# A change to a kernel

A Trainium2 kernel in raw Bass. Each change is traced through the code before it is run; then its result is given, and at the end why.

## The inputs

From the reference program:

~~~python
D_MODEL = 1024
BATCH = 1
SEQ = 256
DEPTH = 2
N_META = 16
N_A_LAYERS = DEPTH // 2
N_B_LAYERS = DEPTH - N_A_LAYERS
N_HEADS = 8
HEAD_DIM = D_MODEL // N_HEADS
N_KV_HEADS = 2
GROUP = N_HEADS // N_KV_HEADS
ROPE_THETA = 500000.0
IDX_HEADS = 4
IDX_DIM = 64
INDEX_TOPK = 256
Q_BLOCK = 128
PEER_HEADS = 8
PEER_QUERY_DIM = 256
PEER_HALF = PEER_QUERY_DIM // 2
N_KEYS = 128
N_EXPERTS = N_KEYS * N_KEYS
PEER_TOPK = 16
PEER_CHUNK = 128
RMS_EPS = 1e-6
A_Q = N_HEADS * HEAD_DIM
A_K = N_KV_HEADS * HEAD_DIM
A_V = N_KV_HEADS * HEAD_DIM
A_QI = IDX_HEADS * IDX_DIM
A_KI = IDX_DIM
A_WI = IDX_HEADS
A_COLS = A_Q + A_K + A_V + A_QI + A_KI + A_WI
A_SPLITS = [A_Q, A_Q + A_K, A_Q + A_K + A_V, A_Q + A_K + A_V + A_QI, A_Q + A_K + A_V + A_QI + A_KI]
kernel_name = "yoco_dsa_stickbreak_peer_meta"
_drawn_inputs = setup_inputs
def setup_inputs(seed: int = 0) -> dict:
    key = jax.random.key(seed)
    ks = jax.random.split(key, 20)
    f32 = jnp.float32
    hd = N_HEADS * HEAD_DIM
    def nrm(k, shape, scale):
        return jax.random.normal(k, shape, f32) * scale
    def gain(k, shape):
        return 1.0 + 0.02 * jax.random.normal(k, shape, f32)
    return {
        "x": nrm(ks[0], (BATCH, SEQ, D_MODEL), 1.0),
        "meta_tokens": nrm(ks[1], (N_META, D_MODEL), 1.0),
        "a_norm": gain(ks[2], (N_A_LAYERS, D_MODEL)),
        "a_w_in": nrm(ks[3], (N_A_LAYERS, D_MODEL, A_COLS), D_MODEL ** -0.5),
        "a_q_norm": gain(ks[4], (N_A_LAYERS, HEAD_DIM)),
        "a_k_norm": gain(ks[5], (N_A_LAYERS, HEAD_DIM)),
        "a_w_o": nrm(ks[6], (N_A_LAYERS, hd, D_MODEL), hd ** -0.5),
        "kv_norm": gain(ks[7], (D_MODEL,)),
        "kv_w": nrm(ks[8], (D_MODEL, 2 * N_KV_HEADS * HEAD_DIM), D_MODEL ** -0.5),
        "b_norm": gain(ks[9], (N_B_LAYERS, D_MODEL)),
        "b_w_q": nrm(ks[10], (N_B_LAYERS, D_MODEL, hd), D_MODEL ** -0.5),
        "b_w_o": nrm(ks[11], (N_B_LAYERS, hd, D_MODEL), hd ** -0.5),
        "ffn_norm": gain(ks[12], (DEPTH, D_MODEL)),
        "peer_w_q": nrm(ks[13], (DEPTH, D_MODEL, PEER_HEADS * PEER_QUERY_DIM), D_MODEL ** -0.5),
        "peer_subkeys": nrm(ks[14], (DEPTH, 2, N_KEYS, PEER_HALF), PEER_HALF ** -0.5),
        "peer_u": nrm(ks[15], (DEPTH, N_EXPERTS, D_MODEL), D_MODEL ** -0.5),
        "peer_v": nrm(ks[16], (DEPTH, N_EXPERTS, D_MODEL), 0.1),
    }
def setup_inputs(seed=0):
    import zlib
    import numpy as np
    out = dict(_drawn_inputs(seed))
    spreads = {}
    factors = {'a_q_norm': 8.0, 'a_k_norm': 8.0, 'kv_norm': 4.544, 'b_norm': 8.0, 'ffn_norm': 5.525}
    for name, (base, spread) in spreads.items():
        noise = np.random.default_rng([zlib.crc32(name.encode()), seed]).standard_normal(out[name].shape)
        drawn = base * np.exp(spread * noise) if base else spread * noise
        out[name] = __import__('jax').numpy.asarray(drawn.astype(out[name].dtype))
    for name, factor in factors.items():
        out[name] = (out[name] * factor).astype(out[name].dtype)
    return out
~~~

## The kernel

This version passes the check below. Parts that the changes do not touch are left out, as marked.

~~~python
from contextlib import ExitStack
import concourse.bass as bass
from concourse import mybir
F32 = mybir.dt.float32
U32 = mybir.dt.uint32
ALU = mybir.AluOpType
ACT = mybir.ActivationFunctionType
AX = mybir.AxisListType
P = 128
D = 1024
KC = D // P
META = 16
TILES = 3
NT = [META, P, P]
OFF = [0, META, META + P]
T = META + 2 * P
KEYS = [META, META + P, T]
HEADS = 8
KV = 2
GROUP = HEADS // KV
IDX_HEADS = 4
TOPK = 64
Q_COLS = HEADS * 128
A_COLS = 1860
# ... lines 25 to 29 left out
IDX_SCALE = 1.0 / 16.0
# ... lines 31 to 35 left out
WB = 6
RING = 8
LAG = 13
TAIL = (9, 11, 13, 15)
XC = META + P
class Chain:
    def __init__(self, eng, sem):
        self.eng, self.sem, self.n = eng, sem, 0
# ... lines 44 to 48 left out
    def do(self, ins):
        self.mark(ins)
        self.need()
def build(nc, x, meta, a_norm, a_w_in, a_q_norm, a_k_norm, a_w_o, kv_norm, kv_w, b_norm, b_w_q, b_w_o,
# ... lines 53 to 55 left out
    with ExitStack() as ctx:
        def sb(name, cols, dt=F32, rows=P):
            return ctx.enter_context(nc.sbuf_tensor(name, [rows, cols], dt))
        def sem(name):
            return ctx.enter_context(nc.semaphore(name))
        bank = ctx.enter_context(nc.psum_tensor("banks", [P, 8, 512], F32))
        arena = sb("arena", 16 * D)
        ring = arena[:, :].rearrange("p (k d) -> p k d", d=D)
        w_r = arena[:, 0:KC * (A_COLS - Q_COLS)].rearrange("p (c n) -> p c n", n=A_COLS - Q_COLS)
        w_q = arena[:, 8 * D:8 * D + KC * Q_COLS].rearrange("p (c n) -> p c n", n=Q_COLS)
        wb_t = sb("weight_blocks", WB * D)
        wb = wb_t[:, :].rearrange("p (s c n) -> p s c n", s=WB, n=512)
        hx_t = sb("residual", TILES * D)
        hx = hx_t[:, :].rearrange("p (i d) -> p i d", d=D)
        x1_t = sb("x_norm_T", KC * XC)
        xT = x1_t[:, :].rearrange("p (c n) -> p c n", n=XC)
        x2_t = sb("kv_norm_T", KC * XC)
        xT2 = x2_t[:, :].rearrange("p (c n) -> p c n", n=XC)
# ... lines 74 to 77 left out
        s_t = sb("scores", 9 * 2 * P)
        S0 = s_t[:, :].rearrange("p (h k) -> p h k", k=2 * P)
        xr_t = sb("x_rows", TILES * D)
        XR = xr_t[:, :].rearrange("p (i d) -> p i d", d=D)
        dg_t = sb("diagonals", 16 * P)
        DG = dg_t[:, :].rearrange("p (k m) -> p k m", m=P)
        l_t = sb("logits", GROUP * T)
        L = l_t[:, :].rearrange("p (h k) -> p h k", k=T)
        re_t = sb("index_scores_and_softplus", 2 * GROUP * T)
        r_t, e_t = re_t[:, 0:GROUP * T], re_t[:, GROUP * T:2 * GROUP * T]
        E4 = e_t.rearrange("p (h k) -> p h k", k=T)
        SC, WK = e_t[:, 0:T], e_t[:, T:2 * T]
        R4 = r_t.rearrange("p (h k) -> p h k", k=T)
        C4 = R4
        q_t = [sb("q_T0", HEADS * META), sb("q_T1", HEADS * P), sb("q_T2", HEADS * P)]
        qT = [a[:, :].rearrange("p (h n) -> p h n", h=HEADS) for a in q_t]
        pt_t = sb("weights_T", 3 * 512)
        PT = pt_t[:, :].rearrange("p (j m) -> p j m", m=512)
        TMP = pt_t[:, 0:1280]
# ... lines 97 to 105 stand in the diff
        V = V_t[:, :].rearrange("p (i d) -> p i d", d=256)
        kT_t = sb("keys_T", KV * T)
        kT = kT_t[:, :].rearrange("p (g k) -> p g k", k=T)
        kiT = sb("index_keys_T", T)
        qi_t = [None, sb("index_queries_T1", 2 * P), sb("index_queries_T2", 2 * P)]
        qiT = [None] + [a[:, :].rearrange("p (a n) -> p a n", n=P) for a in qi_t[1:]]
        WI_t = sb("index_weights", TILES * IDX_HEADS)
        WI = WI_t[:, :].rearrange("p (i h) -> p i h", i=TILES)
# ... lines 114 to 118 left out
        qg = sb("q_gain", P)
        kg = sb("k_gain", P)
# ... lines 121 to 147 left out
        DOT = [sb(f"dots{p}", SEL) for p in range(2)]
# ... lines 149 to 155 left out
        hs = sb("head_sums", 40)
        red = sb("reductions", 24)
        m8 = sb("max8", 8)
# ... lines 159 to 167 stand in the diff
        s_const = sem("s_const")
        s_constp = sem("s_constp")
# ... lines 170 to 177 left out
        s_xT = sem("s_xT")
        s_proj = sem("s_proj")
        s_pj = sem("s_pj")
        s_pjd = sem("s_pjd")
        s_hms = sem("s_hms")
        s_hroot = sem("s_hroot")
# ... lines 184 to 189 stand in the diff
        s_logit = sem("s_logit")
        s_zread = sem("s_zread")
# ... lines 192 to 200 left out
        s_oT = sem("s_oT")
# ... lines 202 to 219 left out
        s_actc = sem("s_actc")
        NORM = {("a", 1): 0, ("a", 0): 1, ("a", 2): 2, ("f0", 1): 3, ("f0", 0): 4, ("f0", 2): 5,
# ... lines 222 to 233 stand in the diff
        for _l, _i in ((0, 1), (0, 2), (1, 1), (1, 2)):
            for _k, _m in ((("pq", 4),) if _l == 0 else (("kv", 2), ("bq", 2), ("pq", 4))):
# ... lines 236 to 238 left out
        for _l, _i, _n in ((0, 1, 4), (0, 2, 4), (0, 0, 1), (1, 1, 4), (1, 2, 4)):
# ... lines 240 to 255 stand in the diff
        def logits_at(l, i, g):
# ... lines 257 to 266 stand in the diff
        GROUPS = ([(0, 1, j) for j in range(8)] + [(0, 0, 0)] + [(0, 2, j) for j in range(8)] +
# ... lines 268 to 319 left out
        def _(sp):
            sp.dma_start(hx[:, 1, :], x[0, 0:P, :]).then_inc(s_x[1], 16)
            sp.dma_start(hx[:META, 0, :], meta).then_inc(s_x[0], 16)
            for n, g in enumerate((a_norm[0], kv_norm, b_norm[0], ffn_norm[0], ffn_norm[1])):
# ... lines 324 to 361 stand in the diff
            sp.wait_ge(s_out, 32)
        @block.gpsimd
        def _(pool):
# ... lines 365 to 384 left out
            pool.sem_inc(s_const, 1)
            def gather(table, ids, k, slot):
                pool.indirect_dma_start(
                    out=ring[:, slot, :], out_offset=None, in_=table,
                    in_offset=bass.IndirectOffsetOnAxis(ap=ids[:, k:k + 1], axis=0)).then_inc(s_ld[slot], 16)
# ... lines 390 to 398 stand in the diff
                if n == 0 and k == 0:
                    pool.wait_ge(s_proj, PARTS[0, "q"])
                if 16 * n + k >= RING:
                    pool.wait_ge(s_vused, 16 * n + k + 1 - RING)
# ... lines 403 to 409 left out
        def _(act):
            c = Chain(act, s_actc)
            A = act.activation
            def norm(kind, i):
# ... lines 414 to 422 left out
                else:
                    act.wait_ge(s_res, WO_CHUNK[0 if kind == "f0" else 1, i or 2] + 2)
                A(XH[:n, :], hx[:n, i, :], ACT.Square, accum_out=SSQ[:n, k:k + 1]).then_inc(s_ssq, 1)
                act.wait_ge(s_ms, k + 1)
                A(RT[:n, k:k + 1], MS[:n, k:k + 1], ACT.Sqrt).then_inc(s_root, 1)
                act.wait_ge(s_rstd, k + 1)
                A(XH[:n, :], hx[:n, i, :], ACT.Copy, scale=RS[:n, k:k + 1]).then_inc(s_xh, 1)
# ... lines 430 to 459 stand in the diff
                act.wait_ge(s_e1, u + 1)
                if l == 0:
                    z = logits_at(l, i, g)[:n, :, :keys]
                    A(z, z, ACT.Exp).then_inc(s_e2, 1)
                else:
                    c.do(A(E4[:n, :, :keys], E4[:n, :, :keys], ACT.Exp, scale=-1.0))
                    A(E4[:n, :, :keys], E4[:n, :, :keys], ACT.Ln, bias=1.0).then_inc(s_e2, 1)
            def soft_d(l, i, g):
                n, keys, u = NT[i], KEYS[i], 2 * ATT[l, i] + g
                act.wait_ge(s_e3, u - 6 + 1)
                A(L[:n, :, :keys], L[:n, :, :keys], ACT.Exp).then_inc(s_probb, 1)
            def turned(l, i, g):
                n, u = NT[i], 2 * ATT[l, i] + g
                act.wait_ge(s_PTp, u + 1)
                A(weights_at(l, i, g)[:n, i, :GROUP * n], bank[:n, turn_bank(l, i, g, i), :GROUP * n], ACT.Copy).then_inc(s_PT, 1)
            def pv(l, i, g):
                n, u = NT[i], 2 * ATT[l, i] + g
                act.wait_ge(s_pv, u + 1)
                A(oT[i][:, GROUP * g:GROUP * (g + 1), :],
                  bank[:, pv_bank(l, i, g), :GROUP * n].rearrange("p (h n) -> p h n", n=n), ACT.Copy).then_inc(s_oT, 1)
            def pq(l, i, m):
                if m % 4 < 3:
                    return
                q, e, se = m // 4, EVENTS[l, i, "pq", m // 4], SCORES[l, i, m // 4]
                w = XC if (l, i) == (0, 2) else P
                b = 2 + 2 * (e % 2)
                act.wait_ge(s_wbu, first_block(l, i, "pq") + m + 1)
                if se:
                    act.wait_ge(s_s, se - 1)
                src = bank[:, b:b + 2, 0:2 * w].rearrange("p b (m n) -> p b m n", n=w)
                if w == XC:
                    A(QM[:, :, :].rearrange("p c (h t) -> p h c t", t=META)[:, 2 * q:2 * q + 2], src[:, :, :, 0:META], ACT.Copy)
                A(QT[:, q % 2, :, 0:w].rearrange("p (b m) n -> p b m n", b=2), src, ACT.Copy).then_inc(s_ev, 1)
            def scores(l, i, q):
                se = SCORES[l, i, q]
                act.wait_ge(s_s, se + 1)
                if i == 0:
                    A(S0[:, 8, :], bank[:, 0, 0:2 * P], ACT.Copy).then_inc(s_S, 1)
                    return
                if (l, i) != (0, 1):
                    prev = {(0, 2): 0, (1, 1): 9, (1, 2): 17}[l, i]
                    act.wait_ge(s_ids, prev + 2 * q + 2)
                A(S0[:, 2 * q:2 * q + 2, :], bank[:, q % 2, :].rearrange("p (h k) -> p h k", h=2), ACT.Copy).then_inc(s_S, 1)
            def kv(i, m):
# ... lines 504 to 511 left out
                A(V[:, i, :], bank[:, 4, 0:256], ACT.Copy).then_inc(s_ev, 1)
            def bq(i, m):
# ... lines 514 to 516 left out
                act.wait_ge(s_wbu, first_block(1, i, "bq") + m + 1)
                A(qT[i][:, m - 3:m + 1, :], bank[:, 2 + 2 * (e % 2), :].rearrange("p (h n) -> p h n", n=P), ACT.Copy).then_inc(s_ev, 1)
# ... lines 519 to 542 stand in the diff
            def gelu(n, half):
                a = slice(8 * half, 8 * half + 8)
# ... lines 545 to 547 left out
                A(GL[:, a], DOT[n % 2][:, a], ACT.Gelu).then_inc(s_gelu, 1)
# ... lines 549 to 580 left out
        def _(dve):
# ... lines 582 to 593 left out
            def norm(kind, i):
                k, n = NORM[kind, i], NT[i]
                dve.wait_ge(s_ssq, k + 1)
                ts(MS[:n, k:k + 1], SSQ[:n, k:k + 1], 1.0 / D, EPS, ALU.mult, ALU.add).then_inc(s_ms, 1)
                dve.wait_ge(s_root, k + 1)
                inverse_root(RS[:n, k:k + 1], MS[:n, k:k + 1], RT[:n, k:k + 1], nt_[:n, 0:1]).then_inc(s_rstd, 1)
            def xt(kind, i):
# ... lines 601 to 608 left out
                for hf in range(2):
                    dve.wait_ge(s_xhT, 2 * k + hf + 1)
                    src = bank[:, 4 + hf, :4 * n].rearrange("p (c n) -> p c n", n=n)
                    for gain, dst in outs:
                        a = GAIN[gain] * 8 + 4 * hf
                        tt(dst[:, 4 * hf:4 * hf + 4, o:o + n], src,
                           gcol[:, a:a + 4].unsqueeze(2).broadcast_to([P, 4, n]), ALU.mult).then_inc(s_xT, 1)
            def xrow(l, i):
                n = NT[i]
                dve.wait_ge(s_grow, 16 * (l + 1))
                if i == 0:
                    dve.wait_ge(s_xr0, 1)
                    tt(XR[:, 0, :], bank[:, 0:2, :].rearrange("p b n -> p (b n)"), grow[:, :], ALU.mult).then_inc(s_xr, 1)
# ... lines 622 to 688 stand in the diff
            def select(i):
                n, keys = NT[i], KEYS[i]
                dve.wait_ge(s_relu, i)
# ... lines 692 to 695 left out
                for r in range(TOPK // 8):
                    src, dst = (SC, WK) if r % 2 == 0 else (WK, SC)
# ... lines 698 to 701 left out
            def turned(l, i, g):
                n, u = NT[i], 2 * ATT[l, i] + g
                if i:
                    dve.wait_ge(s_PTp, u + 1)
                    for j in range(i):
                        kn = NT[j]
                        ins = dve.tensor_copy(weights_at(l, i, g)[:kn, j, :GROUP * n], bank[:kn, turn_bank(l, i, g, j), :GROUP * n])
                    ins.then_inc(s_PTd, 1)
# ... lines 710 to 746 left out
            def soft_d(l, i, g):
                n, keys = NT[i], KEYS[i]
# ... lines 749 to 753 left out
            def res(l, i, m):
# ... lines 755 to 757 left out
                if (l, i) == (0, 2):
                    tt(hx[:META, 0, d], hx[:META, 0, d], bank[:META, 4, :], ALU.add)
                tt(hx[:, i, d], hx[:, i, d], bank[:, 3 + 2 * m, :], ALU.add).then_inc(s_res, 1)
# ... lines 761 to 792 stand in the diff
                if p:
# ... lines 794 to 885 left out
        def _(pe):
            mm = pe.matmul
            def put(dst, src):
                return pe.transpose(dst, src, ident[:src.shape[0], :src.shape[0]])
# ... lines 890 to 895 left out
            def xht(kind, i):
                k, n = NORM[kind, i], NT[i]
                pe.wait_ge(s_xh, k + 1)
                for hf in range(2):
                    if k:
                        pe.wait_ge(s_xT, XTC[k - 1])
                    for m in range(4):
# ... lines 903 to 966 stand in the diff
                for h in range(GROUP):
                    ins = mm(logit_banks(l, i, g)[:, h, :], qT[i][:, GROUP * g + h, :], kT[:, g, :keys], start=True, stop=True)
                ins.then_inc(s_logit, 1)
            def turn(l, i, g):
                n, u = NT[i], 2 * ATT[l, i] + g
                if l == 0:
                    pe.wait_ge(s_prob, u + 1)
                else:
                    pe.wait_ge(s_probb, u - 6 + 1)
                for j in range(i + 1):
                    for h in range(GROUP):
                        ins = put(bank[:, turn_bank(l, i, g, j), h * n:h * n + n],
                                  logits_at(l, i, g)[:n, h, OFF[j]:OFF[j] + P])
                ins.then_inc(s_PTp, 1)
            def pv(l, i, g):
                n, u = NT[i], 2 * ATT[l, i] + g
                pe.wait_ge(s_PT, u + 1)
                if i:
                    pe.wait_ge(s_PTd, PTD[l, i] + g + 1)
                for j in range(i + 1):
                    kn = NT[j]
# ... lines 988 to 1009 stand in the diff
                for k in range(2):
                    h = 2 * (m % 4) + k
                    ins = mm(bank[:, 3 + 2 * hf, :], oT[i][:, h, :], w[:, k, :], start=h == 0, stop=h == HEADS - 1)
                    if (l, i) == (0, 2):
                        ins = mm(bank[:META, 4, :], oT[0][:, h, :], w[:, k, :], start=h == 0, stop=h == HEADS - 1)
                ins.then_inc(s_wbu, 1)
# ... lines 1016 to 1018 left out
            def pq(l, i, m):
# ... lines 1020 to 1032 left out
            def scores(l, i, q):
                se = SCORES[l, i, q]
                if se:
                    pe.wait_ge(s_S, se)
                pe.wait_ge(s_ev, EVENTS[l, i or 2, "pq", q if i else 3] + 1)
                for k in range(4 if i else 2):
                    qs = QM[:, k, :] if i == 0 else QT[:, q % 2, k, :][:, META:XC] if (l, i) == (0, 2) else QT[:, q % 2, k, 0:P]
                    ins = mm(bank[:, q % 2, P * k:P * k + P], qs, skT[:, 2 * l + k % 2, :], start=True, stop=True)
                ins.then_inc(s_s, 1)
# ... lines 1042 to 1063 left out
            def bq(i, m):
# ... lines 1065 to 1067 left out
                for k in range(2):
                    cc = 2 * (m % 4) + k
                    for h in range(4):
                        ins = mm(bank[:, to, P * h:P * h + P], ws[:, k, P * h:P * h + P], xT[:, cc, META:META + P],
                                 start=cc == 0 and h == 0, stop=cc == KC - 1, skip_group_check=True)
                ins.then_inc(s_wbu, 1)
            gap = {"xhT": xht, "qkT": qk_t, "logits": logits, "turn": turn, "pv": pv, "wo": wo,
# ... lines 1075 to 1117 stand in the diff
                pe.wait_ge(s_ld[slot], 16 * (2 * n + k // RING + 1))
                first = k == 0 and (n == 0 or n - 1 in ENDS)
# ... lines 1120 to 1133 left out
    cols = []
# ... lines 1135 to 1138 left out
    return np.ascontiguousarray(np.concatenate(cols, axis=1).astype(np.float32))
# ... lines 1140 to 1154 left out
~~~

## The check

Each version is built for the chip and then run in the instruction-level simulator with its race detector on. The run must end, and the outputs must be finite and agree with the reference within bounds. A version can fail by a data race, a semaphore race, a deadlock, NaN or inf, wrong values, a read of memory that it has not written, or a refusal by the build. The simulator fills memory that was never written with NaN and refuses most reads of bytes that still belong to an earlier tile.

## Change 1, to the kernel above

~~~diff
--- before.py
+++ after.py
@@ -97,9 +97,11 @@
         o_t = [sb("heads_T0", HEADS * META), sb("heads_T", HEADS * P)]
         oT = [a[:, :].rearrange("p (h n) -> p h n", h=HEADS) for a in o_t]
         oT = [oT[0], oT[1], oT[1]]
-        PJ = {(1, "all"): s_t[:, 0:1920], (0, "k"): xr_t[:, 0:1920], (0, "q"): xr_t[:, 0:Q_COLS],
-              (2, "k"): re_t[:, 256:2176], (2, "q"): xr_t[:, 2 * D:2 * D + Q_COLS]}
+        PJ = {1: s_t[:, 0:1920], 0: xr_t[:, 0:1920], 2: re_t[:, 256:2176]}
+        PJ = {(i, part): a for i, a in PJ.items() for part in ("x", "k", "qa", "qb")}
+        PJ[0, "q"], PJ[2, "q"] = xr_t[:, 0:Q_COLS], xr_t[:, 2 * D:2 * D + Q_COLS]
         PJ = {k: a.rearrange("p (b d) -> p b d", d=P) for k, a in PJ.items()}
+        JUNK, TMPX = dg_t[:, 0:P], dg_t[:, P:P + 160]
         XH = sb("x_norm", D)
         grow = sb("ffn_gain_row", D)
         V_t = sb("values", TILES * 256)
@@ -159,9 +161,8 @@
         s_x = [sem(f"s_x{i}") for i in range(TILES)]
         s_small = sem("s_small")
         s_rope = sem("s_rope")
-        s_win = [sem(f"s_win{c}") for c in range(KC)]
+        s_win = [sem(f"s_win{c}") for c in range(8)]
         s_wb = [sem(f"s_wb{k}") for k in range(WB)]
-        s_pre = [sem(f"s_pre{k}") for k in range(8)]
         s_wbu = sem("s_wbu")
         s_ev = sem("s_ev")
         s_grow = sem("s_grow")
@@ -184,6 +185,7 @@
         s_roped = sem("s_roped")
         s_qkT = sem("s_qkT")
         s_qk = sem("s_qk")
+        s_ix = sem("s_ix")
         s_qkd = sem("s_qkd")
         s_idx = sem("s_idx")
         s_relu = sem("s_relu")
@@ -222,12 +224,20 @@
                 ("b", 0): 6, ("b", 1): 7, ("f1", 1): 8, ("b", 2): 9, ("f1", 2): 10}
         XTC = [2, 4, 6, 8, 10, 12, 14, 18, 20, 24, 26]
         GAIN = {"a": 0, "kv": 1, "b": 2, "f0": 3, "f1": 4}
-        PARTS = {(1, "all"): 1, (0, "k"): 2, (2, "k"): 3, (2, "q"): 4, (0, "q"): 5}
-        WITH_Q = {(1, "all"): 1, (2, "q"): 2, (0, "q"): 3}
-        WITH_K = {(1, "all"): 1, (0, "k"): 2, (2, "k"): 3}
+        PARTS = {p: n + 1 for n, p in enumerate(((1, "x"), (0, "x"), (0, "k"), (1, "k"), (1, "qa"), (1, "qb"),
+                                                 (2, "x"), (2, "k"), (2, "q"), (0, "q")))}
+        EVICTED = {p: n + 1 for n, p in enumerate(((1, "x"), (0, "x"), (1, "qa"), (1, "qb"), (2, "x"), (2, "q"), (0, "q")))}
+        COPIED = {0: 1, 1: 2, 2: 3}
+        NORMED = {p: n + 1 for n, p in enumerate(((0, "k"), (1, "k"), (1, "qa"), (1, "qb"), (2, "k"), (2, "q"), (0, "q")))}
+        INDEXED = {1: 1, 0: 2, 2: 3}
+        TURNED = {p: n + 1 for n, p in enumerate(("x", "k", (1, "qa"), (1, "qb"), (2, "x"), (2, "k"), (2, "q"), (0, "q")))}
+        WITH_Q = {(1, "qa"): 1, (1, "qb"): 2, (2, "q"): 3, (0, "q"): 4}
+        KEPT = {"x": 1, "k": 2, (2, "x"): 3, (2, "k"): 4}
         ATT = {(0, 1): 0, (0, 0): 1, (0, 2): 2, (1, 1): 3, (1, 2): 4}
         STEPS = {(0, 1): 0, (0, 2): 24, (1, 1): 48, (1, 2): 84}
-        STREAM = ([("a_wo", m) for m in range(8)] + [("pq0", m) for m in range(16)]) * 2 + \
+        WO_FIRST = (0, 1, 4, 5, 2, 3, 6, 7)
+        STREAM = [("a_wo", m) for m in WO_FIRST] + [("pq0", m) for m in range(16)] + \
+                 [("a_wo", m) for m in range(8)] + [("pq0", m) for m in range(16)] + \
                  ([("kv", m) for m in range(4)] + [("b_wq", m) for m in range(8)] +
                   [("b_wo", m) for m in range(8)] + [("pq1", m) for m in range(16)]) * 2
         EVENTS = {}
@@ -240,16 +250,17 @@
             for _q in range(_n):
                 SCORES[_l, _i, _q] = len(SCORES)
         WO_CHUNK = {(0, 1): 0, (0, 2): 2, (1, 1): 4, (1, 2): 6}
-        PBANK = {(1, "all"): 0, (0, "k"): 6, (2, "k"): 6, (0, "q"): 6, (2, "q"): 6}
-        KBANK = [4, 2, 6]
+        PBANK = {(1, "x"): 3, (0, "x"): 7, (0, "k"): 6, (1, "k"): 2, (1, "qa"): 0, (1, "qb"): 1, (2, "x"): 7, (2, "k"): 6,
+                 (2, "q"): 6, (0, "q"): 6}
+        PCOLS = {"x": (1536, A_COLS), "k": (1024, 1536), "qa": (0, 512), "qb": (512, 1024)}
         def turn_bank(l, i, g, j):
-            return 2 * g + j if (l, i) == (0, 1) else (0, 4, 5)[j]
+            return 2 - 2 * g + j if (l, i) == (0, 1) else (0, 4, 5)[j]
         def pv_bank(l, i, g):
-            return 4 + g if (l, i) == (0, 1) else 3
+            return 4 if (l, i) == (0, 1) else 3
         def logit_banks(l, i, g):
             n, keys = NT[i], KEYS[i]
             if (l, i) == (0, 1):
-                return bank[:n, 2 * g:2 * g + 2, :].rearrange("p b (t k) -> p (b t) k", k=256)[:, :, :keys]
+                return bank[:n, 2 - 2 * g:4 - 2 * g, :].rearrange("p b (t k) -> p (b t) k", k=256)[:, :, :keys]
             return bank[:n, 0:4, :keys]
         def weights_at(l, i, g):
             return XH[:, :].rearrange("p (j m) -> p j m", m=512) if (l, i, g) == (0, 1, 1) else PT
@@ -257,10 +268,7 @@
             return R4 if (l, i, g) == (0, 1, 1) else L
         PTD = {(0, 1): 0, (0, 2): 2, (1, 1): 4, (1, 2): 6}
         FIN = {(0, 1): 1, (0, 0): 2, (0, 2): 3, (1, 1): 4, (1, 2): 5}
-        HEAD_RANGE = {"all": (0, 10), "q": (0, 8), "k": (8, 10)}
-        PRE = range(8, 16)
-        def ring_block(b):
-            return b if b < 8 else b - 8
+        HEAD_RANGE = {"q": (0, 8), "qa": (0, 4), "qb": (4, 8), "k": (8, 10)}
         def first_block(l, i, kind):
             at = {"wo": 0, "pq": 8} if l == 0 else {"kv": 0, "bq": 4, "wo": 12, "pq": 20}
             return STEPS[l, i] + at[kind]
@@ -324,38 +332,31 @@
                 sp.dma_start(g_rows[8 * n:8 * n + 8, :], g.rearrange("(c p) -> c p", p=P)).then_inc(s_small, 16)
             sp.dma_start(sk_rows, peer_subkeys.rearrange("l c k d -> k (l c) d")).then_inc(s_small, 16)
             w_rows = a_w_in[0].rearrange("(c p) n -> p c n", p=P)
-            for c in range(KC):
-                sp.dma_start(w_q[:, c, :], w_rows[:, c, 0:Q_COLS]).then_inc(s_win[c], 16)
-                sp.dma_start(w_r[:, c, :], w_rows[:, c, Q_COLS:A_COLS]).then_inc(s_win[c], 16)
-                if c == 0:
-                    sp.dma_start(hx[:, 2, :], x[0, P:2 * P, :]).then_inc(s_x[2], 16)
-                if c == 1:
+            for k, part in enumerate(("x", "k", "qa", "qb")):
+                a, z = PCOLS[part]
+                for hf in range(2):
+                    c = slice(4 * hf, 4 * hf + 4)
+                    w = w_q[:, c, a:z] if a < Q_COLS else w_r[:, c, a - Q_COLS:z - Q_COLS]
+                    sp.dma_start(w, w_rows[:, c, a:z]).then_inc(s_win[2 * k + hf], 16)
+                if part == "x":
                     sp.dma_start(RO[:META, 0, :], rope[0:META, :]).then_inc(s_rope, 16)
                     sp.dma_start(RO[:, 1:3, :], rope[META:T, :].rearrange("(i p) c -> p i c", p=P)).then_inc(s_rope, 16)
                     sp.dma_start(qg[:, :], a_q_norm.broadcast_to([P, P])).then_inc(s_rope, 16)
                     sp.dma_start(kg[:, :], a_k_norm.broadcast_to([P, P])).then_inc(s_rope, 16)
+                if part == "k":
+                    sp.dma_start(hx[:, 2, :], x[0, P:2 * P, :]).then_inc(s_x[2], 16)
             sp.dma_start(grow[:, :], ffn_norm[0:1].broadcast_to([P, D])).then_inc(s_grow, 16)
             rows = {"a_wo": a_w_o[0], "b_wo": b_w_o[0], "pq0": peer_w_q[0], "pq1": peer_w_q[1], "kv": kv_w,
                     "b_wq": b_w_q[0]}
             rows = {k: w.rearrange("(c p) n -> p c n", p=P) for k, w in rows.items()}
-            for b in [*range(WB), *PRE, *range(WB, 8), *range(16, len(STREAM))]:
-                kind, m = STREAM[b]
-                if b == PRE[0]:
-                    sp.wait_ge(s_proj, PARTS[2, "k"])
-                if b not in PRE and b >= WB:
-                    old = ring_block(b) - WB
-                    sp.wait_ge(s_wbu, old + 1 if old < 8 else old + 9)
+            for b, (kind, m) in enumerate(STREAM):
+                if b >= WB:
+                    sp.wait_ge(s_wbu, b - WB + 1)
                 if b == STEPS[1, 1]:
                     sp.wait_ge(s_xr, 3)
                     sp.dma_start(grow[:, :], ffn_norm[1:2].broadcast_to([P, D])).then_inc(s_grow, 16)
                 at, cols = 2 * (m % 4), 512 * (m // 4)
-                if b in PRE:
-                    k = b - PRE[0]
-                    sp.dma_start(ring[:, k, :].rearrange("p (c n) -> p c n", n=512),
-                                 rows[kind][:, at:at + 2, cols:cols + 512]).then_inc(s_pre[k], 16)
-                    continue
-                k = ring_block(b) % WB
-                sp.dma_start(wb[:, k, :, :], rows[kind][:, at:at + 2, cols:cols + 512]).then_inc(s_wb[k], 16)
+                sp.dma_start(wb[:, b % WB, :, :], rows[kind][:, at:at + 2, cols:cols + 512]).then_inc(s_wb[b % WB], 16)
             for i in (1, 2):
                 sp.wait_ge(s_fin, FIN[1, i])
                 sp.dma_start(out[0, (i - 1) * P:i * P, :], hx[:, i, :]).then_inc(s_out, 16)
@@ -390,9 +391,9 @@
             def u_rows_of(n, k):
                 if k == 0:
                     pool.wait_ge(s_ids, n + 1)
-                if 16 * n + k < RING:
-                    pool.wait_ge(s_wbu, PRE[k] + 1)
-                else:
+                    if n == 0:
+                        pool.wait_ge(s_proj, PARTS[2, "k"])
+                if 16 * n + k >= RING:
                     pool.wait_ge(s_dots, 16 * n + k + 1 - RING)
                 gather(u_rows, IDS[n % 4], k, k % RING)
             def v_rows_of(n, k):
@@ -430,30 +431,41 @@
             def project(i, part):
                 n, b, pj = NT[i], PBANK[i, part], PJ[i, part]
                 act.wait_ge(s_proj, PARTS[i, part])
-                if part != "k":
+                if part == "q":
                     ins = A(pj[:n, 0:8, :], bank[:n, b:b + 2, :].rearrange("p b (h d) -> p (b h) d", d=P), ACT.Copy)
-                    b += 2
-                if part != "q":
-                    if i == 0:
-                        ins = A(pj[:n, 14, 0:64], bank[:n, b + 1, 0:64], ACT.Copy)
-                    else:
-                        A(pj[:n, 12:15, :].rearrange("p b d -> p (b d)")[:, 0:320], bank[:n, b + 1, 0:320], ACT.Copy)
-                        ins = A(WI[:n, i, :], bank[:n, b + 1, 320:324], ACT.Copy)
+                elif part != "x":
+                    h0 = HEAD_RANGE[part][0]
+                    A(pj[:n, h0:h0 + 4, :], bank[:n, b, :].rearrange("p (h d) -> p h d", d=P), ACT.Copy)
+                    for h in range(4):
+                        ins = A(JUNK[:n, :], bank[:n, b, P * h:P * h + P], ACT.Square, accum_out=hs[:n, h0 + h:h0 + h + 1])
+                elif i == 0:
+                    ins = A(pj[:n, 14, 0:64], bank[:n, b, 0:64], ACT.Copy)
+                else:
+                    A(pj[:n, 12:15, :].rearrange("p b d -> p (b d)")[:, 0:320], bank[:n, b, 0:320], ACT.Copy)
+                    ins = A(WI[:n, i, :], bank[:n, b, 320:324], ACT.Copy)
                 ins.then_inc(s_pj, 1)
             def qk(i, part):
                 n, h0, h1 = NT[i], *HEAD_RANGE[part]
-                act.wait_ge(s_hms, PARTS[i, part])
+                act.wait_ge(s_hms, NORMED[i, part])
                 A(hs[:n, 20 + h0:20 + h1], hs[:n, h0:h1], ACT.Sqrt).then_inc(s_hroot, 1)
             def qk_out(i, part):
-                n = NT[i]
-                act.wait_ge(s_qkT, PARTS[i, part])
-                src = bank[:, 0:2, :].rearrange("p b (h n) -> p (b h) n", n=n) if n == P else \
-                    bank[:, 0, :8 * n].rearrange("p (h n) -> p h n", n=n)
-                A(qT[i][:, :, :], src, ACT.Copy).then_inc(s_qk, 1)
+                n, (h0, h1) = NT[i], HEAD_RANGE[part]
+                act.wait_ge(s_qkT, TURNED[i, part])
+                if part in ("qa", "qb"):
+                    src = bank[:, 4 if part == "qa" else 5, :].rearrange("p (h n) -> p h n", n=n)
+                else:
+                    src = bank[:, 0:2, :].rearrange("p b (h n) -> p (b h) n", n=n) if n == P else \
+                        bank[:, 0, :8 * n].rearrange("p (h n) -> p h n", n=n)
+                A(qT[i][:, h0:h1, :], src, ACT.Copy).then_inc(s_qk, 1)
             def select(i):
-                n = NT[i]
+                n, keys = NT[i], KEYS[i]
                 act.wait_ge(s_idx, i)
-                A(R4[:n, :, :KEYS[i]], bank[:n, 0:4, :KEYS[i]], ACT.Relu, scale=IDX_SCALE).then_inc(s_relu, 1)
+                if i == 1:
+                    src = bank[:n, 0:2, :].rearrange("p b (t k) -> p (b t) k", k=256)[:, :, :keys]
+                    A(R4[:n, :, :keys], src, ACT.Relu, scale=IDX_SCALE).then_inc(s_relu, 1)
+                else:
+                    A(R4[:n, 0:3, :keys], bank[:n, 0:3, :keys], ACT.Relu, scale=IDX_SCALE)
+                    A(R4[:n, 3, :keys], bank[:n, 6, :keys], ACT.Relu, scale=IDX_SCALE).then_inc(s_relu, 1)
             def soft(l, i, g):
                 n, keys, t = NT[i], KEYS[i], ATT[l, i]
                 u = 2 * t + g
@@ -519,24 +531,29 @@
             gap = {"norm": norm, "qk": qk, "qk_out": qk_out, "soft_a": soft, "soft_d": soft_d, "turned": turned,
                    "pv": pv, "pq": pq, "scores": scores, "kv": kv, "bq": bq}
             act.wait_ge(s_const, 2)
-            for i in (1, 0, 2):
-                norm("a", i)
-            project(1, "all")
-            qk(1, "all")
-            project(0, "k")
+            norm("a", 1)
+            norm("a", 0)
+            project(1, "x")
+            project(0, "x")
+            norm("a", 2)
             qk(0, "k")
-            qk_out(1, "all")
             select(1)
+            qk(1, "k")
+            project(1, "qa")
+            qk(1, "qa")
+            project(1, "qb")
+            qk_out(1, "qa")
+            qk(1, "qb")
+            qk_out(1, "qb")
             for g in range(2):
                 soft(0, 1, g)
-            project(2, "k")
+            project(2, "x")
             for g in range(2):
                 turned(0, 1, g)
-            for g in range(2):
                 pv(0, 1, g)
+            select(2)
+            norm("f0", 1)
             qk(2, "k")
-            norm("f0", 1)
-            select(2)
             def gate_exp(m):
                 act.wait_ge(s_best, m + 1)
                 A(GE[:, :], best[:, :], ACT.Exp, bias=nb0[:, :], accum_out=GS[:, 0:1]).then_inc(s_gexp, 1)
@@ -622,67 +639,68 @@
                     return
                 dve.wait_ge(s_xh, NORM[("f0", "f1")[l], i] + 1)
                 tt(XR[:, i, :], XH[:, :], grow[:, :], ALU.mult).then_inc(s_xr, 1)
-            def rotate(view, i, hd, at, heads):
+            def rotate(view, i, hd, at, heads, tmp=TMP):
                 n = NT[i]
                 cos = RO[:n, i, at:at + hd].unsqueeze(1).broadcast_to([n, heads, hd])
                 sin = RO[:n, i, at + hd:at + 2 * hd].unsqueeze(1).broadcast_to([n, heads, hd])
                 a, b = view[:, :, 0:hd], view[:, :, hd:2 * hd]
                 w = heads * hd
-                t = [TMP[:n, m * w:(m + 1) * w].rearrange("p (h d) -> p h d", d=hd) for m in range(4)]
+                t = [tmp[:n, m * w:(m + 1) * w].rearrange("p (h d) -> p h d", d=hd) for m in range(4)]
                 tt(t[0], a, cos, ALU.mult)
                 tt(t[1], b, sin, ALU.mult)
                 tt(t[2], b, cos, ALU.mult)
                 c.do(tt(t[3], a, sin, ALU.mult))
                 tt(a, t[0], t[1], ALU.subtract)
                 return tt(b, t[2], t[3], ALU.add)
-            def project(i, part):
-                n, b = NT[i], PBANK[i, part] + (2 if part == "all" else 0)
-                dve.wait_ge(s_proj, PARTS[i, part])
-                dve.tensor_copy(PJ[i, part][:n, 8:10, :], bank[:n, b, 0:256].rearrange("p (b d) -> p b d", d=P))
+            def project(i):
+                n, b = NT[i], PBANK[i, "k"]
+                dve.wait_ge(s_proj, PARTS[i, "k"])
+                dve.tensor_copy(PJ[i, "k"][:n, 8:10, :], bank[:n, b, 0:256].rearrange("p (b d) -> p b d", d=P))
                 dve.tensor_copy(V[:n, i, :], bank[:n, b, 256:512]).then_inc(s_pjd, 1)
+            def index(i):
+                n, pj, a = NT[i], PJ[i, "x"], 0 if i else 4
+                dve.wait_ge(s_pj, EVICTED[i, "x"])
+                heads = pj[:n, 12:15, :].rearrange("p b (t d) -> p (b t) d", d=64)
+                c.do(rotate(heads[:, a:5, :], i, 8, 32, 5 - a, TMPX))
+                dve.tensor_copy(pj[:n, 14, 64:128], pj[:n, 14, 0:64]).then_inc(s_ix, 1)
             def qk(i, part):
-                n, p, pj = NT[i], PARTS[i, part], PJ[i, part]
+                n, p, pj = NT[i], NORMED[i, part], PJ[i, part]
                 h0, h1 = HEAD_RANGE[part]
                 heads = h1 - h0
-                dve.wait_ge(s_pj, p)
-                if part != "q":
-                    dve.wait_ge(s_pjd, WITH_K[i, part])
+                if part == "k":
+                    dve.wait_ge(s_pjd, COPIED[i])
+                else:
+                    dve.wait_ge(s_pj, EVICTED[i, part])
                 qk = pj[:n, h0:h1, :]
                 ms, rs, rt, tmp = (hs[:n, 10 * m + h0:10 * m + h1] for m in range(4))
                 if p > 1:
                     dve.wait_ge(s_roped, p - 1)
                 if (i, part) == (2, "k"):
                     dve.wait_ge(s_pv, 2)
-                sq = TMP[:n, :heads * P].rearrange("p (h d) -> p h d", d=P)
-                c.do(tt(sq, qk, qk, ALU.mult))
-                c.do(dve.reduce_sum(ms, sq, AX.X))
+                if part in ("q", "k"):
+                    sq = TMP[:n, :heads * P].rearrange("p (h d) -> p h d", d=P)
+                    c.do(tt(sq, qk, qk, ALU.mult))
+                    c.do(dve.reduce_sum(ms, sq, AX.X))
                 ts(ms, ms, 1.0 / P, EPS, ALU.mult, ALU.add).then_inc(s_hms, 1)
-                if part != "q":
-                    index = pj[:n, 12:15, :].rearrange("p b (t d) -> p (b t) d", d=64)
-                    a = 0 if i else 4
-                    c.do(rotate(index[:, a:5, :], i, 8, 32, 5 - a))
-                    dve.tensor_copy(pj[:n, 14, 64:128], pj[:n, 14, 0:64])
                 dve.wait_ge(s_hroot, p)
                 c.do(inverse_root(rs, ms, rt, tmp))
                 c.do(tt(qk, qk, rs.unsqueeze(2).broadcast_to([n, heads, P]), ALU.mult))
-                if part != "k":
-                    ins = tt(pj[:n, 0:8, :], pj[:n, 0:8, :], qg[:n, :].unsqueeze(1).broadcast_to([n, 8, P]), ALU.mult)
-                if part != "q":
-                    ins = tt(pj[:n, 8:10, :], pj[:n, 8:10, :], kg[:n, :].unsqueeze(1).broadcast_to([n, 2, P]), ALU.mult)
-                c.do(ins)
+                gain = kg if part == "k" else qg
+                c.do(tt(qk, qk, gain[:n, :].unsqueeze(1).broadcast_to([n, heads, P]), ALU.mult))
                 rotate(qk, i, 16, 0, heads).then_inc(s_roped, 1)
-            def k_out(i, part):
-                n, b = NT[i], KBANK[i]
-                dve.wait_ge(s_qkT, PARTS[i, part])
-                if n == P:
-                    dve.tensor_copy(kT[:, :, OFF[i]:OFF[i] + n], bank[:, b, 0:256].rearrange("p (h n) -> p h n", n=n))
-                    dve.tensor_copy(qiT[i][:, :, :], bank[:, b, 256:512].rearrange("p (h n) -> p h n", n=n))
-                    c.do(dve.tensor_copy(kiT[:, OFF[i]:OFF[i] + n], bank[:, b + 1, 0:n]))
-                else:
-                    src = bank[:, b, :3 * n].rearrange("p (h n) -> p h n", n=n)
-                    dve.tensor_copy(kT[:, :, :n], src[:, 0:2, :])
-                    c.do(dve.tensor_copy(kiT[:, :n], src[:, 2, :]))
-                dve.sem_inc(s_qkd, 1)
+            def index_out(i):
+                dve.wait_ge(s_qkT, TURNED["x" if i == 1 else (2, "x")])
+                b = 2 if i == 1 else 6
+                dve.tensor_copy(qiT[i][:, :, :], bank[:, b, 0:256].rearrange("p (h n) -> p h n", n=P))
+                if i == 1:
+                    dve.tensor_copy(kiT[:, 0:META], bank[:, b, 384:400])
+                dve.tensor_copy(kiT[:, OFF[i]:OFF[i] + P], bank[:, b, 256:384]).then_inc(s_qkd, 1)
+            def k_out(i):
+                dve.wait_ge(s_qkT, TURNED["k" if i == 1 else (2, "k")])
+                b = 3 if i == 1 else 7
+                if i == 1:
+                    dve.tensor_copy(kT[:, :, 0:META], bank[:, b, 256:288].rearrange("p (h n) -> p h n", n=META))
+                dve.tensor_copy(kT[:, :, OFF[i]:OFF[i] + P], bank[:, b, 0:256].rearrange("p (h n) -> p h n", n=P)).then_inc(s_qkd, 1)
             def later(i, strict):
                 a = P + META - OFF[i] + strict
                 return LATER[:NT[i], a:a + KEYS[i]]
@@ -761,32 +779,40 @@
             gap = {"norm": norm, "xT": xt, "qk": qk, "soft_a": soft_a, "soft_b": soft_b, "soft_c": soft_c, "soft_d": soft_d,
                    "turned": turned, "res": res,
                    "xrow": xrow}
-            for i in (1, 0, 2):
+            for i in (1, 0):
                 norm("a", i)
                 xt("a", i)
             dve.wait_ge(s_rope, 64)
-            project(1, "all")
-            qk(1, "all")
-            project(0, "k")
+            index(1)
+            index(0)
+            norm("a", 2)
+            index_out(1)
+            project(0)
             qk(0, "k")
-            k_out(1, "all")
-            k_out(0, "k")
             select(1)
+            project(1)
+            qk(1, "k")
+            xt("a", 2)
+            qk(1, "qa")
+            k_out(1)
+            qk(1, "qb")
             for g in range(2):
                 soft_a(0, 1, g)
             for g in range(2):
                 soft_b(0, 1, g)
-            project(2, "k")
-            for g in range(2):
-                turned(0, 1, g)
-            qk(2, "k")
+            turned(0, 1, 0)
+            index(2)
+            turned(0, 1, 1)
+            index_out(2)
+            select(2)
             res(0, 1, 0)
-            k_out(2, "k")
             res(0, 1, 1)
             norm("f0", 1)
             xt("f0", 1)
+            project(2)
+            qk(2, "k")
             xrow(0, 1)
-            select(2)
+            k_out(2)
             def route(m, p):
                 l, i, j = GROUPS[m]
                 s0 = S0[:, j if i else 8, :]
@@ -903,64 +929,84 @@
                         cc = 4 * hf + m
                         ins = put(bank[:, 4 + hf, m * n:m * n + n], XH[:n, P * cc:P * cc + P])
                     ins.then_inc(s_xhT, 1)
-            def queries(i, chunks):
-                n, b = NT[i], PBANK[i, "q"]
-                o = META if i else 0
+            def project(i, part, chunks=range(KC)):
+                n, b = NT[i], PBANK[i, part]
+                src, o = (xT, META) if i == 1 else (xT2, META if i else 0)
                 if chunks[0] == 0:
-                    if i == 0:
-                        pe.wait_ge(s_pj, PARTS[2, "q"])
-                    else:
-                        pe.wait_ge(s_qkd, WITH_K[2, "k"])
+                    pe.wait_ge(s_xT, XTC[NORM["a", i]])
+                    if (i, part) == (1, "k"):
+                        pe.wait_ge(s_qkd, KEPT["x"])
+                    elif part in ("qa", "qb"):
+                        pe.wait_ge(s_relu, 1)
+                    elif (i, part) == (2, "x"):
+                        pe.wait_ge(s_pj, EVICTED[0, "x"])
+                    elif (i, part) == (2, "k"):
+                        pe.wait_ge(s_relu, 2)
+                    elif (i, part) == (2, "q"):
+                        pe.wait_ge(s_pjd, COPIED[2])
+                        pe.wait_ge(s_qkd, KEPT[2, "k"])
+                    elif (i, part) == (0, "q"):
+                        pe.wait_ge(s_pj, EVICTED[2, "q"])
                 for cc in chunks:
-                    for m in range(2):
-                        ins = mm(bank[:n, b + m, :], xT2[:, cc, o:o + n], w_q[:, cc, 512 * m:512 * m + 512],
-                                 start=cc == 0, stop=cc == KC - 1)
-                if chunks[-1] == KC - 1:
-                    ins.then_inc(s_proj, 1)
-            def project(i, part):
-                n, b = NT[i], PBANK[i, part]
-                src = xT if i == 1 else xT2
-                o = META if i else 0
-                if part == "k" and i == 2:
-                    pe.wait_ge(s_pj, PARTS[0, "k"])
-                    pe.wait_ge(s_pjd, WITH_K[0, "k"])
-                pe.wait_ge(s_xT, XTC[NORM["a", i]])
-                cols = [(0, 512), (512, 1024)] if part == "all" else []
-                cols += [(1024, 1536), (1536, A_COLS) if i else (1792, 1856)]
-                for cc in range(KC):
-                    if i == 1:
-                        pe.wait_ge(s_win[cc], 32)
-                        if cc in (2, 5):
-                            xht("a", 0 if cc == 2 else 2)
+                    if cc % 4 == 0 and (i, part) in ((1, "x"), (0, "k"), (1, "qa"), (1, "qb")):
+                        pe.wait_ge(s_win[2 * ("x", "k", "qa", "qb").index(part) + cc // 4], 16)
+                    cols = [(0, 512), (512, 1024)] if part == "q" else [(1792, 1856)] if (i, part) == (0, "x") else [PCOLS[part]]
                     for m, (a, z) in enumerate(cols):
                         w = w_q[:, cc, a:z] if a < Q_COLS else w_r[:, cc, a - Q_COLS:z - Q_COLS]
                         ins = mm(bank[:n, b + m, :z - a], src[:, cc, o:o + n], w, start=cc == 0, stop=cc == KC - 1)
-                ins.then_inc(s_proj, 1)
+                if chunks[-1] == KC - 1:
+                    ins.then_inc(s_proj, 1)
+            def index_t(i):
+                pe.wait_ge(s_ix, INDEXED[0 if i == 1 else 2])
+                b = 2 if i == 1 else 6
+                if i == 2:
+                    pe.wait_ge(s_pjd, COPIED[0])
+                for m in range(3):
+                    ins = put(bank[:, b, P * m:P * m + P], PJ[i, "x"][:, 12 + m, :])
+                if i == 1:
+                    ins = put(bank[:, b, 384:400], PJ[0, "x"][:META, 14, :])
+                ins.then_inc(s_qkT, 1)
+            def k_t(i):
+                pe.wait_ge(s_roped, NORMED[i, "k"])
+                b = 3 if i == 1 else 7
+                pe.wait_ge(s_pj, EVICTED[i, "x"])
+                for m in range(2):
+                    ins = put(bank[:, b, P * m:P * m + P], PJ[i, "k"][:, 8 + m, :])
+                    if i == 1:
+                        a = 256 + META * m
+                        ins = put(bank[:, b, a:a + META], PJ[0, "k"][:META, 8 + m, :])
+                ins.then_inc(s_qkT, 1)
             def qk_t(i, part):
-                n, pj = NT[i], PJ[i, part]
-                pe.wait_ge(s_roped, PARTS[i, part])
+                n, pj, (h0, h1) = NT[i], PJ[i, part], HEAD_RANGE[part]
+                pe.wait_ge(s_roped, NORMED[i, part])
                 if part == "q":
                     pe.wait_ge(s_S, 4)
-                if part != "k":
-                    for h in range(8):
-                        a = h * n
-                        ins = put(bank[:, a // 512, a % 512:a % 512 + n], pj[:n, h, :])
-                if part != "q":
-                    for m, b in enumerate((8, 9, 12, 13, 14) if i else (8, 9, 14)):
-                        a = m * n
-                        ins = put(bank[:, KBANK[i] + a // 512, a % 512:a % 512 + n], pj[:n, b, :])
+                else:
+                    pe.wait_ge(s_xT, XTC[NORM["a", 2]])
+                b = {"q": 0, "qa": 4, "qb": 5}[part]
+                for h in range(h0, h1):
+                    a = (h - h0) * n
+                    ins = put(bank[:, b + a // 512, a % 512:a % 512 + n], pj[:n, h, :])
                 ins.then_inc(s_qkT, 1)
                 if part == "q":
                     pe.wait_ge(s_qk, WITH_Q[i, part])
             def select(i):
-                n = NT[i]
-                pe.wait_ge(s_qkd, WITH_K[i, "k"] if i == 2 else WITH_K[0, "k"])
+                n, keys = NT[i], KEYS[i]
+                pe.wait_ge(s_qkd, KEPT["x" if i == 1 else (2, "x")])
                 for h in range(IDX_HEADS):
                     r = slice(64 * (h % 2), 64 * (h % 2) + 64)
-                    ins = mm(bank[:n, h, :KEYS[i]], qiT[i][r, h // 2, :], kiT[r, :KEYS[i]], start=True, stop=True)
+                    dst = bank[:n, h // 2, 256 * (h % 2):256 * (h % 2) + keys] if i == 1 else bank[:n, (0, 1, 2, 6)[h], :keys]
+                    ins = mm(dst, qiT[i][r, h // 2, :], kiT[r, :keys], start=True, stop=True)
                 ins.then_inc(s_idx, 1)
             def logits(l, i, g):
                 n, keys = NT[i], KEYS[i]
+                if (l, i) == (0, 1):
+                    pe.wait_ge(s_qk, WITH_Q[1, "qb" if g else "qa"])
+                    if g == 0:
+                        pe.wait_ge(s_pjd, COPIED[1])
+                        pe.wait_ge(s_qkd, KEPT["k"])
+                    else:
+                        pe.wait_ge(s_pj, EVICTED[1, "qb"])
                 if l == 1 and g == 0:
                     pe.wait_ge(s_ev, EVENTS[1, i, "bq", 1] + 1)
                     pe.wait_ge(s_S, SCORES[(0, 0, 0) if i == 1 else (1, 1, 3)] + 1)
@@ -988,22 +1034,19 @@
                     ins = mm(bank[:, pv_bank(l, i, g), :GROUP * n], V[:kn, j, P * g:P * g + P], weights_at(l, i, g)[:kn, j, :GROUP * n],
                              start=j == 0, stop=j == i)
                 ins.then_inc(s_pv, 1)
-                if (l, i, g) != (0, 1, 0):
-                    pe.wait_ge(s_oT, u + 1)
+                pe.wait_ge(s_oT, u + 1)
             def weights(b):
-                if b in PRE:
-                    k = b - PRE[0]
-                    pe.wait_ge(s_pre[k], 16)
-                    return ring[:, k, :].rearrange("p (c n) -> p c n", n=512)
-                w = ring_block(b)
-                pe.wait_ge(s_wb[w % WB], 16 * (w // WB + 1))
-                return wb[:, w % WB, :, :]
+                pe.wait_ge(s_wb[b % WB], 16 * (b // WB + 1))
+                return wb[:, b % WB, :, :]
             def two_banks(e):
                 if e >= 2:
                     pe.wait_ge(s_ev, e - 1)
                 return 2 + 2 * (e % 2)
             def wo(l, i, m):
-                b, hf = first_block(l, i, "wo") + m, m // 4
+                b = first_block(l, i, "wo") + m
+                if (l, i) == (0, 1):
+                    m = WO_FIRST[m]
+                hf = m // 4
                 if (l, i) == (0, 2) and m == 4:
                     pe.wait_ge(s_res, WO_CHUNK[l, i] + 1)
                 w = weights(b)
@@ -1075,43 +1118,55 @@
                    "pq": pq, "scores": scores, "xrow0": xrow0, "kv": kv, "bq": bq}
             pe.wait_ge(s_setup, 1)
             xht("a", 1)
-            project(1, "all")
-            project(0, "k")
-            qk_t(1, "all")
-            pe.wait_ge(s_xT, XTC[2])
-            qk_t(0, "k")
-            pe.wait_ge(s_qk, 1)
+            project(1, "x")
+            xht("a", 0)
+            project(0, "x")
+            project(0, "k", range(0, 4))
+            index_t(1)
+            project(0, "k", range(4, 8))
             select(1)
-            pe.wait_ge(s_relu, 1)
-            for g in range(2):
-                logits(0, 1, g)
+            project(1, "k")
+            project(1, "qa")
+            xht("a", 2)
+            project(1, "qb", range(0, 4))
+            k_t(1)
+            project(1, "qb", range(4, 8))
+            qk_t(1, "qa")
+            project(2, "x", range(0, 3))
+            logits(0, 1, 0)
+            project(2, "x", range(3, 6))
+            qk_t(1, "qb")
+            logits(0, 1, 1)
+            project(2, "x", range(6, 8))
+            turn(0, 1, 0)
+            pv(0, 1, 0)
+            for m in range(2):
+                wo(0, 1, m)
+            index_t(2)
+            turn(0, 1, 1)
+            pv(0, 1, 1)
+            wo(0, 1, 2)
+            select(2)
+            for m in range(3, 8):
+                wo(0, 1, m)
             project(2, "k")
-            for g in range(2):
-                turn(0, 1, g)
-            for g in range(2):
-                pv(0, 1, g)
+            xht("f0", 1)
             for m in range(4):
-                wo(0, 1, m)
-            qk_t(2, "k")
+                pq(0, 1, m)
+            k_t(2)
+            scores(0, 1, 0)
             for m in range(4, 8):
-                wo(0, 1, m)
-            select(2)
-            queries(2, range(0, 4))
-            xht("f0", 1)
-            pe.wait_ge(s_relu, 2)
-            for m in range(8):
                 pq(0, 1, m)
-                if m % 4 == 3:
-                    scores(0, 1, m // 4)
-            queries(2, range(4, 8))
-            queries(0, range(0, 8))
+            scores(0, 1, 1)
+            project(2, "q")
+            project(0, "q")
             def v_sum(n, k):
                 l, i, j = GROUPS[n]
                 w, slot = (P if i else META), RING + k % RING
                 if n == NG - 1 and k in TAIL:
                     return
                 if k == 0 and n == 0:
-                    pe.wait_ge(s_pj, PARTS[0, "q"])
+                    pe.wait_ge(s_pj, EVICTED[0, "q"])
                 elif k == 0 and n - 1 in ENDS:
                     pe.wait_ge(s_fin, FIN[l, i] - 1)
                 pe.wait_ge(s_DG, 16 * n + k + 1)
~~~

### Trace

1. Hunks in order.
- PJ is re-keyed by part ("x", "k", "qa", "qb"). JUNK and TMPX are carved from `dg_t`.
- `s_pre` goes and `s_ix` comes. `s_win` stays at eight.
- New count tables arrive (PARTS, EVICTED, COPIED, NORMED, INDEXED, TURNED, WITH_Q, KEPT), with `WO_FIRST` and a new STREAM head.
- PBANK, `turn_bank`, `pv_bank` and `logit_banks` change. KBANK, WITH_K and PRE go.
- SP loads weights by column part, and the `wb` ring is sequential.
- Pool's first u gather waits on `s_proj`.
- ACT gains split evictions, square sums, and a select over banks 0,1 or 0,1,2,6.
- DVE gains `index`, `index_out` and a smaller `k_out`.
- PE gains `index_t`, `k_t`, chunked `project` and a reordered `wo`. All three main sequences are reordered.

2. Do the counts match issue order?
- PE `s_proj`: 1x, 0x, 0k, 1k, qa, qb, 2x, 2k, 2q, 0q = 1..10, as in PARTS.
- ACT `s_pj`: 1x, 0x, qa, qb, 2x = 1..5, as in EVICTED.
- DVE `s_pjd`: tiles 0, 1, 2. `s_ix`: 1, 0, 2.
- `s_hms` and `s_roped`: 0k, 1k, qa, qb, 2k.
- `s_qkT`: index_t(1), k_t(1), qa, qb, index_t(2), k_t(2) = 1..6. `s_qkd`: index_out(1), k_out(1), index_out(2), k_out(2) = 1..4.
All agree.

3. Input DMAs: `s_win[2*k+hf]` covers indices 0..7, each raised by 16 once. PE waits for 16 at cc 0 and 4 of each part's first user. (0,"x") uses columns 1792:1856, inside "x", which PE already awaited in project(1,"x"). (0,"k") precedes (1,"k") and carries the "k" wait. The four rope and gain loads sum to 64, matching `wait_ge(s_rope, 64)`.

4. Early PSUM banks.
- project(1,x) uses 3, project(0,x) uses 7, and 0k uses 6.
- index_t(1) writes bank 2, columns 0:400. project(1,"k") reuses bank 2 behind `s_qkd` 1, raised on the last DVE copy of index_out.
- select(1) uses banks 0,1. qa overwrites 0 and qb overwrites 1 after `s_relu` 1.
- k_t(1) overwrites bank 3 behind `s_pj` 1.
- qk_t qa and qb take 4 and 5 behind XTC[2]=6, so xt("a",2) has finished with both.
No reader is left unordered there.

5. Attention banks.
- logits g=0 is `2 - 2*g` = banks 2,3. DVE finished 2 (`s_pjd` 2) and 3 (`s_qkd` 2).
- g=1 is banks 0,1 behind `s_pj` 4; `s_qk` 2 supplies the queries.
- turn(0,1,0) writes 2,3 behind `s_prob` 1. pv g=0 writes bank 4, whose qa read ended with `s_qk` 1.
- turn(0,1,1) writes 0,1. pv g=1 reuses 4, and the now unconditional `pe.wait_ge(s_oT, u + 1)` orders it after the ACT read.

6. Can a group interrupted by another lose its written bits? By the Trainium skill (PSUM), a start clears the whole bank on its quadrants. project(0,k) in bank 6 is split around bank 2, qb in bank 1 around bank 3, and 2x in bank 7 around banks 2,3,5,0,1. The wo group in 3 stays open across the turn in 0,1, pv in 4, index_t(2) in 6 and select(2) in 0,1,2,6; the one in 5 only across select(2). None shares a bank.

7. select(2): bank 2 was read by DVE turned(0,1,0), covered by PE's `s_PTd` wait. Banks 0,1 are covered by the g=1 waits. Bank 6 was read by index_out(2), and `s_qkd` 3 covers it. ACT reads heads at 0,1,2 and 6, matching `(0, 1, 2, 6)[h]`. project(2,"k") takes 6 only after `s_relu` 2; pq's bank 2 follows it.

8. Does PJ[2] collide with `re_t` users? Its x blocks are columns 1792:2176. R4 is 0:1088, SC 1088:1360 and WK 1360:1632, so select(2) misses them. Its k blocks, 1280:1536, do overlap SC/WK, but DVE itself writes them in project(2), after select(2). E4 covers the x blocks. ACT's old project(2,"k") wrote the same columns after both softs; whether soft_b(0,1) reads them is in omitted lines.

9. Scratch: TMPX needs 4*5*8 = 160 columns, exactly its width, and JUNK lies beside it at 0:128. Rotations on TMPX are separated by `c.do(rotate(...))`. JUNK is rewritten by ACT four times unread, with no wait between the four; this is taken as closed on a FIFO engine, though that order alone may not satisfy the race detector. Square sums land in `hs[h0+h]`; DVE waits on `s_pj`, attached to the last square. TMP overlaps PT, but qk(2,"k") waits `s_pv` 2.

10. Deadlock walk.
- PE index_t(1) needs `s_ix` 2: ACT projects 1x and 0x after two norms, and DVE needs only the xht calls PE already issued.
- ACT select(1) needs PE select(1), which needs index_out(1), before DVE select(1).
- PE k_t(1) needs roped 2. ACT qk(1,k) follows select(1), so this moves.
- qb: ACT qk_out(qa) needs roped 3, which DVE reaches without qb.
- DVE index(2) needs `s_pj` 5. PE finished 2x before turn(0,1,0), and ACT projects it before turned. DVE turned(0,1,1) needs PE past index_t(2), which index(2) releases.
- select(2), res, norm f0, xht f0 and qk(2,k) follow in compatible order.
No cycle appears.

11. Weight ring: SP for b>=6 waits `s_wbu` b-5, and PE waits `16*(b//6+1)` on slot b%6. Both are sequential. Pool's u rows overwrite `w_r` only after `s_proj` 8, its last use. The v rows retain `PARTS[0, "q"]` = 10.

12. Reordered wo: positions 0..7 carry chunks 0,1,4,5,2,3,6,7. STREAM loads the same permutation, and b is computed before m is remapped, so the weights match. Bank 3 starts at chunk 0 and is complete only after position 5; bank 5 starts at position 2 and completes at position 7. Does DVE res(0,1,0) still wait long enough? Its wait is in omitted lines 755 to 757. If it counts `s_wbu` to first_block+4, it would be released with chunks 0,1,4,5 done and could read bank 3 while chunks 2,3 are written: a race. If it counts a per-half increment tied to `m % 4 == 3` after the remap, it is right, because chunk 3 follows 0,1,2 and chunk 7 follows 4,5,6. Three omitted lines after `ins.then_inc(s_wbu, 1)` in wo leave room for that. The printed lines do not decide it.

13. Later banks: xht("f0",1) waits on `s_xh`, which waits for both res steps. k_t(2) writes bank 7 behind `s_pj` 5. project(2,"q") takes 6,7 behind `s_pjd` 3 and `s_qkd` 4, and (0,"q") behind `s_pj` 6. These close.

14. Weighing: every printed handoff closes. The riskiest new access is the residual add's read of bank 3 under the permuted wo order, with its wait unseen. The riskiest printed one is pv g=1 reusing bank 4, closed by `pe.wait_ge(s_oT, u + 1)`. No fault is shown in printed code, so a pass is expected; a race at the residual add is the main alternative.

Verdict before the run: it passes the check (chance of passing: 66 in 100).

### Result

The version failed with a data race.

~~~text
PsumBankConflict: PSUM bank conflict (core 0): PE WRITE(banks) and the earlier PE WRITE(banks) both use PSUM bank 0, partitions 0-31, and nothing orders them: the earlier instruction is PE instruction #50 and engine PE is only synchronized with PE instructions through #45. PSUM collision: two Tensor Engine matmuls from different row tiles (stationary operands at SBUF partitions 0 and 64, tiling mode 64x128) write the same PSUM bank quadrant (partitions 0-127 and 0-127) without ordering. The PE array runs different row tiles of one tiling mode concurrently; on trn2 this is NRT error 1004 (PSUM_COLLISION) at 4 or more fp32 columns per matmul and silently wrong sums at 1-2 columns.
Prior Instruction I-10121 :  PE Matmult wait:S[s_qkd]>=1 out=[dt.float32@banks_set:[[4096, 128], [1, 144]]] in=[dt.float32@index_keys_T_set:[[272, 64], [1, 144]], dt.float32@index_queries_T1_set:[[256, 64], [1, 128]]] start_tensor_calc=True stop_tensor_calc=True tile_size=(64, 128) tile_position=(0, 0) 
Current Instruction I-10122 :  PE Matmult out=[dt.float32@banks_set+256:[[4096, 128], [1, 144]]] in=[dt.float32@index_keys_T_set+17408:[[272, 64], [1, 144]], dt.float32@index_queries_T1_set+16384:[[256, 64], [1, 128]]] start_tensor_calc=True stop_tensor_calc=True tile_size=(64, 128) tile_position=(64, 0) 
~~~

## Why change 1 failed

Another version passed the same check. Against the failing version:

~~~diff
--- before.py
+++ after.py
@@ -101,7 +101,7 @@
         PJ = {(i, part): a for i, a in PJ.items() for part in ("x", "k", "qa", "qb")}
         PJ[0, "q"], PJ[2, "q"] = xr_t[:, 0:Q_COLS], xr_t[:, 2 * D:2 * D + Q_COLS]
         PJ = {k: a.rearrange("p (b d) -> p b d", d=P) for k, a in PJ.items()}
-        JUNK, TMPX = dg_t[:, 0:P], dg_t[:, P:P + 160]
+        JUNK, TMPX = DG[:, 0:8, :], dg_t[:, D:D + 160]
         XH = sb("x_norm", D)
         grow = sb("ffn_gain_row", D)
         V_t = sb("values", TILES * 256)
@@ -437,7 +437,7 @@
                     h0 = HEAD_RANGE[part][0]
                     A(pj[:n, h0:h0 + 4, :], bank[:n, b, :].rearrange("p (h d) -> p h d", d=P), ACT.Copy)
                     for h in range(4):
-                        ins = A(JUNK[:n, :], bank[:n, b, P * h:P * h + P], ACT.Square, accum_out=hs[:n, h0 + h:h0 + h + 1])
+                        ins = A(JUNK[:n, h0 + h, :], bank[:n, b, P * h:P * h + P], ACT.Square, accum_out=hs[:n, h0 + h:h0 + h + 1])
                 elif i == 0:
                     ins = A(pj[:n, 14, 0:64], bank[:n, b, 0:64], ACT.Copy)
                 else:
@@ -461,8 +461,8 @@
                 n, keys = NT[i], KEYS[i]
                 act.wait_ge(s_idx, i)
                 if i == 1:
-                    src = bank[:n, 0:2, :].rearrange("p b (t k) -> p (b t) k", k=256)[:, :, :keys]
-                    A(R4[:n, :, :keys], src, ACT.Relu, scale=IDX_SCALE).then_inc(s_relu, 1)
+                    src = bank[:n, 0:2, :].rearrange("p b (t k) -> p t b k", k=256)[:, :, :, :keys]
+                    A(R4[:n, :, :keys].rearrange("p (t b) k -> p t b k", b=2), src, ACT.Relu, scale=IDX_SCALE).then_inc(s_relu, 1)
                 else:
                     A(R4[:n, 0:3, :keys], bank[:n, 0:3, :keys], ACT.Relu, scale=IDX_SCALE)
                     A(R4[:n, 3, :keys], bank[:n, 6, :keys], ACT.Relu, scale=IDX_SCALE).then_inc(s_relu, 1)
@@ -995,7 +995,7 @@
                 pe.wait_ge(s_qkd, KEPT["x" if i == 1 else (2, "x")])
                 for h in range(IDX_HEADS):
                     r = slice(64 * (h % 2), 64 * (h % 2) + 64)
-                    dst = bank[:n, h // 2, 256 * (h % 2):256 * (h % 2) + keys] if i == 1 else bank[:n, (0, 1, 2, 6)[h], :keys]
+                    dst = bank[:n, h % 2, 256 * (h // 2):256 * (h // 2) + keys] if i == 1 else bank[:n, (0, 1, 2, 6)[h], :keys]
                     ins = mm(dst, qiT[i][r, h // 2, :], kiT[r, :keys], start=True, stop=True)
                 ins.then_inc(s_idx, 1)
             def logits(l, i, g):
~~~

The message names two matmuls of `select(1)`. The loop slices `r = slice(64 * (h % 2), 64 * (h % 2) + 64)`, so head 0 reads its operands at partitions 0-63 and head 1 at 64-127: row tiles (0, 0) and (64, 0) of size 64x128. The changed `dst` for `i == 1` uses bank `h // 2`, so heads 0 and 1 both write bank 0, at columns 0:144 and 256:400, on all 128 output partitions. I-10121 and I-10122 are consecutive matmuls with no wait between them. Heads 2 and 3 repeat the pattern in bank 1 (not run).

The deciding rule is in the skill's PSUM page and in the message: different row tiles of one tiling mode may not write one bank and quadrant at the same time, and software must order them. Disjoint columns do not help.

The replaced line wrote `bank[:n, h, :KEYS[i]]`, one bank per head, which protected the passing kernel.

The repair writes bank `h % 2` at column `256 * (h // 2)`. Bank 0 then holds heads 0 and 2, both from row 0, and bank 1 holds heads 1 and 3, both from row 64. The ScalarE hunk reads the two banks as (t, b), which restores head order 2t+b. This cures the overlap. At 144 fp32 columns a chip would be harmed too: the skill page measured error 1004 at four or more.

The trace in hindsight. Step 4 wrote "select(1) uses banks 0,1" and, for those two banks, checked only the later writers, qa and qb. Step 6 then asked about written bits and never about row tiles. Both assumed that matmuls on one engine need no ordering among themselves. The printed lines were enough: with `h % 2` choosing the partitions and `h // 2` choosing the bank, h = 0 and h = 1 give rows 0 and 64 in the same bank, with no wait inside the loop. Step 7 looked at `(0, 1, 2, 6)[h]`, where each head has its own bank, and did not contrast it with the `i == 1` arm.

Step 9 closed the `JUNK` writes (four for each of qa and qb, eight in all) on "a FIFO engine". The four of each part have no wait between them, and the other version also gives each head its own block of `DG`; whether the detector objects to the shared block is not run.

Step 12 raised a possible race at the residual add. The message does not report it, and the hunks shown leave the wo order alone; the other version passed. Step 14 was false where it said that every printed handoff closes and that no fault is shown in printed code: the two unordered writes of bank 0 are in the printed loop of `select`.

To carry over. When a change packs several matmuls with contraction below 128 into fewer PSUM banks, tabulate each one's operand start partition against its bank and output quadrants. Two different row tiles of one tiling mode in one bank and quadrant need ordering, even on one engine and at disjoint columns.
